# A change to a kernel

A Trainium2 kernel in Tile. Each change is traced through the code before it is run; then its result is given, and at the end why.

## The inputs

From the reference program:

~~~python
D_MODEL = 1024
BATCH = 1
SEQ = 512
DEPTH = 1
PLE_DIM = 256
GLA_HEADS = 4
GLA_DK = D_MODEL // 8
GLA_DV = D_MODEL // 4
GLA_GATE_RANK = 16
GLA_GATE_TAU = 16.0
GLA_CHUNK = 64
MOBA_HEADS = 8
MOBA_DH = D_MODEL // 8
MOBA_BLOCK = 256
MOBA_TOPK = 3
MOBA_QCHUNK = 32
D_FF = 4 * D_MODEL
EPS = 1e-6
IN_SPLITS = (
    GLA_HEADS * GLA_DK,
    GLA_HEADS * GLA_DK,
    GLA_HEADS * GLA_DV,
    GLA_GATE_RANK,
    GLA_HEADS * GLA_DV,
    MOBA_HEADS * MOBA_DH,
    MOBA_HEADS * MOBA_DH,
    MOBA_HEADS * MOBA_DH,
    D_MODEL,
    D_MODEL,
)
N_IN = sum(IN_SPLITS)
kernel_name = 'hybrid_gla_moba_gated_block'
_drawn_inputs = setup_inputs
def setup_inputs(seed: int = 0) -> dict:
    key = jax.random.key(seed)
    ks = jax.random.split(key, 20)
    def nrm(k, shape, fan_in, scale=1.0):
        return jax.random.normal(k, shape, jnp.float32) * (scale * fan_in ** -0.5)
    def gain(k, shape):
        return 1.0 + 0.05 * jax.random.normal(k, shape, jnp.float32)
    return {
        'x': jax.random.normal(ks[0], (BATCH, SEQ, D_MODEL), jnp.float32),
        'p': jax.random.normal(ks[1], (DEPTH, BATCH, SEQ, PLE_DIM), jnp.float32),
        'norm_mix': gain(ks[2], (DEPTH, D_MODEL)),
        'w_in': nrm(ks[3], (DEPTH, D_MODEL, N_IN), D_MODEL),
        'gla_gate_w2': nrm(ks[4], (DEPTH, GLA_GATE_RANK, GLA_HEADS * GLA_DK), GLA_GATE_RANK),
        'gla_gate_b': 0.1 * jax.random.normal(ks[5], (DEPTH, GLA_HEADS * GLA_DK), jnp.float32),
        'gla_out_norm': gain(ks[6], (DEPTH, GLA_HEADS, GLA_DV)),
        'moba_q_norm': gain(ks[7], (DEPTH, MOBA_DH)),
        'moba_k_norm': gain(ks[8], (DEPTH, MOBA_DH)),
        'w_branch_a': nrm(ks[9], (DEPTH, GLA_HEADS * GLA_DV, D_MODEL), GLA_HEADS * GLA_DV),
        'w_branch_b': nrm(ks[10], (DEPTH, MOBA_HEADS * MOBA_DH, D_MODEL), MOBA_HEADS * MOBA_DH),
        'w_out': nrm(ks[11], (DEPTH, D_MODEL, D_MODEL), D_MODEL, 0.5),
        'norm_mlp': gain(ks[12], (DEPTH, D_MODEL)),
        'w_up': nrm(ks[13], (DEPTH, D_MODEL, D_FF), D_MODEL),
        'w_down': nrm(ks[14], (DEPTH, D_FF, D_MODEL), D_FF, 0.5),
        'norm_ple': gain(ks[15], (DEPTH, D_MODEL)),
        'w_ple_gate': nrm(ks[16], (DEPTH, D_MODEL, D_MODEL), D_MODEL),
        'w_ple': nrm(ks[17], (DEPTH, PLE_DIM, D_MODEL), PLE_DIM, 0.5),
    }
def setup_inputs(seed=0):
    import zlib
    import numpy as np
    out = dict(_drawn_inputs(seed))
    spreads = {}
    factors = {'norm_mix': 3.034,
     'gla_gate_w2': 3.316,
     'gla_gate_b': 7.771,
     'gla_out_norm': 6.732,
     'moba_q_norm': 8.0,
     'moba_k_norm': 8.0,
     'norm_ple': 200.0,
     'norm_mlp': 7.497,
     'p': 5.672,
     'w_ple_gate': 8.0,
     'w_ple': 5.676}
    for name, (base, spread) in spreads.items():
        noise = np.random.default_rng([zlib.crc32(name.encode()), seed]).standard_normal(out[name].shape)
        drawn = base * np.exp(spread * noise) if base else spread * noise
        out[name] = __import__('jax').numpy.asarray(drawn.astype(out[name].dtype))
    for name, factor in factors.items():
        out[name] = (out[name] * factor).astype(out[name].dtype)
    return out
~~~

## The kernel

This version passes the check below.

~~~python
from contextlib import ExitStack
import concourse.bass as bass
import concourse.tile as tile
from concourse import mybir
from concourse._compat import with_exitstack
from concourse.masks import make_identity
F32 = mybir.dt.float32
F32R = mybir.dt.float32r
AF = mybir.ActivationFunctionType
ALU = mybir.AluOpType
PSUM = bass.MemoryType.PSUM
P = 128
T = 512
D = 1024
KT = D // P
NT = T // P
EPS = 1e-6
MH = 8
GH = 4
QSCALE = float(P) ** -0.5
C_MIX, C_MLP, C_PLE, C_ON, C_Q, C_K, C_B, NCOL = 0, 8, 16, 24, 32, 33, 34, 38
N_MQK, N_GQK, N_GR, N_GA, N_GB = 0, 16, 24, 32, 40
@with_exitstack
def kernel_body(ctx: ExitStack, tc: tile.TileContext, xT, pT, w_in, w_val, w_glr, w2, cols,
                      w_a, w_b, w_out, w_up, w_down, w_gate, w_ple, outT):
    nc = tc.nc
    const = ctx.enter_context(tc.tile_pool(name="const", bufs=1))
    big = ctx.enter_context(tc.tile_pool(name="big", bufs=1))
    wp = ctx.enter_context(tc.tile_pool(name="wp", bufs=3))
    tmp = ctx.enter_context(tc.tile_pool(name="tmp", bufs=2))
    accp = ctx.enter_context(tc.tile_pool(name="acc", bufs=2, space=PSUM))
    auxp = ctx.enter_context(tc.tile_pool(name="aux", bufs=6, space=PSUM))
    ctx.enter_context(tc.manual_schedule())
    uid = [0]
    def nm(s):
        uid[0] += 1
        return f"{s}_{uid[0]}"
    def f32(ap):
        return ap.bitcast(F32)
    def slot(tag, shape, dt=F32):
        return big.tile(shape, dt, tag=tag, name=nm(tag))
    ATT0 = 5
    NWARM = 8
    BUFS = {"e": 3, "s": 1}
    WHI, WLO = 5, 4
    def tt(tag, dt=F32):
        return tmp.tile([P, T], dt, tag=tag, name=nm(tag), bufs=BUFS.get(tag, 2))
    def bank(pool=auxp, tag="aux"):
        return pool.tile([P, T], F32, tag=tag, name=nm(tag))
    def c3(a):
        return a.rearrange("p (n c) -> p n c", c=P)
    V, A, G, PE = nc.vector, nc.scalar, nc.gpsimd, nc.tensor
    A.preload_act_table_set("natural_log_exp_and_others")
    col = const.tile([P, NCOL], F32, name="col")
    A.dma_start(out=col, in_=cols)
    def split(hi, lo, src, eng=None):
        A.activation(hi, src, AF.Copy)
        (eng or V).tensor_tensor(lo, src, f32(hi), ALU.subtract)
    def scaled_split(hi, lo, x, g):
        A.activation(hi, x, AF.Copy, scale=g)
        V.scalar_tensor_tensor(lo, x, g, f32(hi), ALU.mult, ALU.subtract)
    def mm3(ps, a, b, start=True, stop=True):
        PE.matmul(ps, a[0], b[0], start=start, stop=False)
        PE.matmul(ps, a[0], b[1], start=False, stop=False)
        PE.matmul(ps, a[1], b[0], start=False, stop=stop)
    jobs = []
    def spawn(gen, wait=0):
        jobs.append([gen, wait])
    def tick():
        due = []
        for j in list(jobs):
            if j[1] > 0:
                j[1] -= 1
            else:
                due.append(j)
        while due:
            again = []
            for j in due:
                try:
                    n = next(j[0])
                except StopIteration:
                    jobs.remove(j)
                    continue
                if n:
                    j[1] = n - 1
                else:
                    again.append(j)
            due = again
    def once(f):
        f()
        yield 1
    stream, raws, ready = [], [], []
    fetched = [0]
    def fetch():
        if fetched[0] < len(stream):
            src = stream[fetched[0]]
            fetched[0] += 1
            if src.shape[2] == 16:
                raw = wp.tile(list(src.shape), F32, tag="rawg", name=nm("rawg"), bufs=1)
                nc.sync.dma_start(out=raw, in_=src)
                raws.append((raw, None))
                return
            hi = wp.tile(list(src.shape), F32R, tag="whi", name=nm("whi"), bufs=WHI)
            G.dma_start(out=hi, in_=src)
            raws.append((hi, src))
    def halves(hi, lo, src, eng=None):
        A.activation(hi, src, AF.Copy)
        yield 0
        (eng or V).tensor_tensor(lo, src, f32(hi), ALU.subtract)
    def low_rank(g1, g2, raw):
        g1, g2 = (g.rearrange("p k (n c) -> p k n c", c=16) for g in (g1, g2))
        for i in range(0, 8, 2):
            A.activation(g1[:, :, i], raw, AF.Copy)
            A.activation(g2[:, :, i], raw, AF.Copy)
        yield 0
        for i in range(0, 8, 2):
            V.tensor_tensor(g1[:, :, i + 1], raw, f32(g1[:, :, i]), ALU.subtract)
            V.tensor_scalar(g2[:, :, i + 1], raw, 0.0, None, ALU.mult)
    def lower_half(hi, lo, src):
        A.activation(lo, f32(hi), AF.Copy, scale=-1.0)
        yield 0
        G.dma_start(out=lo, in_=src, accum_op=ALU.add)
    def convert():
        if raws:
            x, src = raws.pop(0)
            lo = wp.tile([P, KT, P] if src is None else list(src.shape), F32R, tag="wlo",
                         name=nm("wlo"), bufs=WLO)
            if src is None:
                hi = wp.tile([P, KT, P], F32R, tag="whi", name=nm("whi"), bufs=WHI)
                job = low_rank(hi, lo, x)
            else:
                hi = x
                job = lower_half(hi, lo, src)
            ready.append((hi, lo))
            jobs.insert(0, [job, 0])
            fetch()
    def gemm_fm(n, act, evac, nu=1):
        for i in range(n):
            ps = bank(accp, "acc")
            for u in range(nu):
                w = ready.pop(0)
                for half in range(2):
                    for k in range(4 * half, 4 * half + 4):
                        mm3(ps, (w[0][:, k], w[1][:, k]), act(8 * u + k),
                            u == 0 and k == 0, u == nu - 1 and k == KT - 1)
                    if half:
                        convert()
                    tick()
            evac(i, ps)
    def gemm_tm(act, evac, first=None):
        ps = [bank(accp, "acc"), bank(accp, "acc"), bank(), bank()]
        for u in range(4):
            w = first(u) if first else ready.pop(0)
            order = [(k, m) for k in range(2) for m in range(NT)]
            if u == 3:
                order = [(k, m) for m in range(NT) for k in range(2)]
            for j, (k, m) in enumerate(order):
                a = act(2 * u + k)
                ms = slice(m * P, (m + 1) * P)
                mm3(ps[m], (a[0][:, ms], a[1][:, ms]), (w[0][:, k], w[1][:, k]),
                    u == 0 and k == 0, u == 3 and k == 1)
                if j == 3 or j == 7:
                    if j == 7:
                        convert()
                    tick()
                if u == 3 and k == 1:
                    evac(m, ps[m])
    def kt_of(hi, lo):
        return lambda k: (hi[:, k], lo[:, k])
    for g in range(2):
        for u in range(4):
            stream.append(w_val[g, u])
    for i in range(N_GQK):
        stream.append(w_in[i, 0])
    stream.append(w_glr)
    for g in range(2, 4):
        for u in range(4):
            stream.append(w_val[g, u])
    for i in range(N_GQK, N_GB):
        stream.append(w_in[i, 0])
        if i == N_GA + 7:
            stream += [w_a[j, 0] for j in range(8)]
    stream += [w_in[N_GB + j, 0] for j in range(8)]
    stream += [w_b[j, 0] for j in range(8)] + [w_out[j, 0] for j in range(8)]
    for half in range(2):
        stream += [w_up[16 * half + j, 0] for j in range(16)]
        stream += [w_down[j, 2 * half + u] for j in range(8) for u in range(2)]
    stream += [w_ple[0]] + [w_gate[j, 0] for j in range(8)] + [w_ple[1]]
    ident = const.tile([P, P], F32, name="ident")
    make_identity(nc, ident)
    onef = const.tile([P, P], F32, name="onef")
    G.memset(onef, 1.0)
    ones = {}
    for n in (D, P, 256):
        ones[n] = const.tile([P, P], F32R, name=f"ones{n}")
        V.tensor_scalar(ones[n], onef, 1.0 / n, None, ALU.mult)
    pre = bank()
    for _ in range(NWARM):
        PE.matmul(pre, ones[P], ones[P].rearrange("p (o c) -> p o c", o=1).to_broadcast([P, NT, P]),
                  start=True, stop=True)
    epsc = const.tile([P, 1], F32, name="epsc")
    V.memset(epsc, EPS)
    dist = const.tile([P, T], F32, name="dist")
    G.iota(dist, pattern=[[-1, T]], base=T - P, channel_multiplier=1,
           allow_small_or_imprecise_dtypes=True)
    G.affine_select(dist, dist, pattern=[[-1, T]], compare_op=ALU.is_ge, fill=1e36,
                    base=T - P, channel_multiplier=1)
    gq = const.tile([P, 1], F32, name="gq")
    gk = const.tile([P, 1], F32, name="gk")
    gon = const.tile([P, 8], F32, name="gon")
    def gains():
        V.tensor_scalar(gq, col[:, C_Q:C_Q + 1], 0.5 * QSCALE, None, ALU.mult)
        V.tensor_scalar(gk, col[:, C_K:C_K + 1], -0.5, None, ALU.mult)
        V.tensor_scalar(gon, col[:, C_ON:C_ON + 8], -0.5, None, ALU.mult)
    def mean_sq(sh, sl, n):
        ps = bank()
        PE.matmul(ps, ones[n], sh, start=True, stop=False)
        PE.matmul(ps, ones[n], sl, start=False, stop=True)
        return ps
    def rsqrt_m2(ps):
        y, w = tt("y"), tt("w")
        A.activation(y, ps, AF.Ln, bias=epsc)
        A.activation(y, y, AF.Exp, scale=-0.5)
        A.activation(w, y, AF.Square)
        yield 0
        V.scalar_tensor_tensor(w, ps, EPS, w, ALU.add, ALU.mult)
        V.scalar_tensor_tensor(y, w, -3.0, y, ALU.add, ALU.mult)
        return y
    def norm_end(r, s):
        sh, sl = tt("qh", F32R), tt("ql", F32R)
        split(sh, sl, s)
        yield 1
        ps = mean_sq(sh, sl, D)
        yield 1
        y = yield from rsqrt_m2(ps)
        V.tensor_scalar(r, y, -0.5, None, ALU.mult)
    def add_square(s, x, k):
        if k == 0:
            A.activation(s, x, AF.Square)
        else:
            q = tt("q2")
            A.activation(q, x, AF.Square)
            V.tensor_tensor(s, s, q, ALU.add)
    x0 = slot("a6", [P, KT, T])
    h_hi = slot("a0", [P, KT, T], F32R)
    h_lo = slot("a1", [P, KT, T], F32R)
    h = kt_of(h_hi, h_lo)
    R = const.tile([P, T], F32, tag="R", name="R0")
    rtok = const.tile([P, NT], F32, name="rtok")
    def load_x(k):
        nc.sync.dma_start(out=x0[:, k], in_=xT[:, k])
    first_w = []
    for u in range(2):
        raw = slot(f"c{u}", [P, 2, 512])
        hi = wp.tile([P, 2, 512], F32R, tag="whi", name=nm("whi"), bufs=WHI)
        lo = wp.tile([P, 2, 512], F32R, tag="wlo", name=nm("wlo"), bufs=WLO)
        for k in range(2):
            nc.sync.dma_start(out=raw[:, k], in_=stream[u][:, k])
            load_x(2 * u + k)
        first_w.append((raw, hi, lo))
    fetched[0] = 2
    load_x(4)
    load_x(5)
    fetch()
    load_x(6)
    load_x(7)
    def split_x(k):
        scaled_split(h_hi[:, k], h_lo[:, k], x0[:, k], col[:, C_MIX + k:C_MIX + k + 1])
    def split_first(u, k):
        raw, hi, lo = first_w[u]
        split(hi[:, k], lo[:, k], raw[:, k])
        split_x(2 * u + k)
    split_first(0, 0)
    split_first(0, 1)
    def first(u):
        if u == 0:
            split_first(1, 0)
            split_first(1, 1)
            fetch()
            return first_w[0][1:]
        if u == 1:
            split_x(4)
            split_x(5)
            return first_w[1][1:]
        if u == 2:
            split_x(6)
            split_x(7)
            gains()
        return ready.pop(0)
    def first_norm():
        s = tt("s")
        for k in range(KT):
            add_square(s, x0[:, k], k)
            if k % 2:
                yield 1
        yield from norm_end(R, s)
        yield 1
        pt = bank()
        for i in range(NT):
            PE.transpose(pt[:, i * P:(i + 1) * P], R[:, i * P:(i + 1) * P], ident)
        yield 1
        V.tensor_copy(rtok, c3(pt)[:, :, 0])
        yield 4
        for i in range(NT):
            V.tensor_scalar(v[:, i], v[:, i], rtok[:, i:i + 1], None, ALU.mult)
            yield 1
    v = slot("a2", [P, NT, D])
    def v_evac(g):
        def f(m, ps):
            A.activation(v[:, m, g * T:(g + 1) * T], ps, AF.Copy)
        return f
    spawn(first_norm(), 6)
    gemm_tm(h, v_evac(0), first)
    gemm_tm(h, v_evac(1))
    ob_hi = slot("a4", [P, KT, T], F32R)
    ob_lo = slot("a5", [P, KT, T], F32R)
    qk = {}
    def qk_norm(hd, e, g, i):
        q2, sh, sl = tt("q2"), tt("qh", F32R), tt("ql", F32R)
        A.activation(q2, e, AF.Square)
        A.activation(sh, q2, AF.Copy)
        yield 0
        G.tensor_tensor(sl, q2, f32(sh), ALU.subtract)
        yield 1
        ps = mean_sq(sh, sl, P)
        yield 1
        y = yield from rsqrt_m2(ps)
        V.scalar_tensor_tensor(y, e, g, y, ALU.mult, ALU.mult)
        yield 1
        if i == 0:
            qk[hd] = slot(f"c{hd % 2}", [P, 4, T], F32R)
        yield from halves(qk[hd][:, i], qk[hd][:, i + 1], y, G)
    def qk_evac(i, ps):
        hd, isk = i // 2, i % 2
        e = tt("e")
        V.tensor_tensor(e, ps, R, ALU.mult)
        spawn(qk_norm(hd, e, gk if isk else gq, 2 * isk))
        if isk:
            spawn(attention(hd), ATT0)
    def attention(hd):
        qh, ql, kh, kl = (qk[hd][:, i] for i in range(4))
        ali = tt("s")
        V.tensor_scalar(ali, dist, 2.0 ** -(hd + 1), None, ALU.mult)
        vs = slot(f"v{hd % 2}", [P, 2, NT, P], F32R)
        split(vs[:, 0], vs[:, 1], v[:, :, hd * P:(hd + 1) * P], G)
        def score(i, ps, c):
            n = (i + 1) * P
            qs = slice(i * P, n)
            mm3(ps[:, c:c + n], (qh[:, qs], ql[:, qs]), (kh[:, :n], kl[:, :n]))
            return ps[:, c:c + n]
        def lower(i, sc):
            n = (i + 1) * P
            t = p[:, i, :n]
            mn = tmp.tile([P, 1], F32, tag="mn", name=nm("mn"), bufs=4)
            sm = tmp.tile([P, 1], F32, tag="sm", name=nm("sm"), bufs=4)
            V.tensor_tensor_reduce(t, sc, ali[:, T - n:], 1.0, 3e38, ALU.add, ALU.min, mn)
            return t, mn, sm
        def soften(t, mn, sm):
            A.activation(t, t, AF.Exp, bias=mn, scale=-1.0, accum_out=sm)
        def normalise(t, mn, sm):
            V.reciprocal(sm, sm)
            V.tensor_scalar(t, t, sm, None, ALU.mult)
        b0, b1 = bank(), bank()
        s3 = score(3, b0, 0)
        s2 = score(2, b1, 0)
        s0 = score(0, b1, 3 * P)
        yield 1
        p = slot(f"c{2 + hd % 2}", [P, NT, T])
        ts = [lower(*z) for z in ((3, s3), (2, s2), (0, s0))]
        b0 = bank()
        s1 = score(1, b0, 0)
        yield 0
        for t in ts:
            soften(*t)
        yield 1
        t1 = lower(1, s1)
        for t in ts:
            normalise(*t)
        yield 0
        soften(*t1)
        yield 1
        normalise(*t1)
        yield 1
        def turn(b, ps, c):
            for i in range(b, NT):
                PE.transpose(ps[:, c + (i - b) * P:c + (i - b + 1) * P], p[:, i, b * P:(b + 1) * P], ident)
            return ps[:, c:c + (NT - b) * P]
        b0, b1 = bank(), bank()
        p0 = turn(0, b0, 0)
        p1 = turn(1, b1, 0)
        p3 = turn(3, b1, 3 * P)
        yield 1
        pt = slot("a6", [P, 2 * NT, T], F32R)
        pth, ptl = pt[:, :NT], pt[:, NT:]
        for b, x in ((0, p0), (1, p1), (3, p3)):
            A.activation(pth[:, b, b * P:], x, AF.Copy)
        b0 = bank()
        p2 = turn(2, b0, 0)
        yield 0
        for b, x in ((0, p0), (1, p1), (3, p3)):
            V.tensor_tensor(ptl[:, b, b * P:], x, f32(pth[:, b, b * P:]), ALU.subtract)
        yield 1
        yield from halves(pth[:, 2, 2 * P:], ptl[:, 2, 2 * P:], p2)
        yield 1
        po = bank()
        for b in range(NT):
            s = slice(b * P, T)
            mm3(po[:, s], (vs[:, 0, b], vs[:, 1, b]), (pth[:, b, s], ptl[:, b, s]), b == 0, b == NT - 1)
        yield 1
        yield from halves(ob_hi[:, hd], ob_lo[:, hd], po)
    def load_w2():
        nonlocal w2s
        raw, w2s = tt("q2"), tt("qh", F32R)
        nc.sync.dma_start(out=raw, in_=w2)
        yield 3
        A.activation(w2s, raw, AF.Copy)
        yield 0
        V.tensor_tensor(w2s[64:96], raw[64:96], f32(w2s[64:96]), ALU.subtract)
    w2s = None
    spawn(load_w2(), 24)
    gemm_fm(16, h, qk_evac)
    ps = bank(accp, "acc")
    w = ready.pop(0)
    for half in range(2):
        for k in range(4 * half, 4 * half + 4):
            PE.matmul(ps, w[0][:, k], h_hi[:, k], start=k == 0, stop=False)
            PE.matmul(ps, w[1][:, k], h_lo[:, k], start=False, stop=k == KT - 1)
        if half:
            convert()
        tick()
    glf, glr = tt("e"), tt("ql", F32R)
    V.tensor_tensor(glf, ps, R, ALU.mult)
    def split_glr():
        A.activation(glr, glf, AF.Copy)
        yield 0
        V.tensor_tensor(glr[32:64], glf[32:64], f32(glr[32:64]), ALU.subtract)
    spawn(split_glr())
    gates = {}
    gv = aTs = Ss = None
    def gla_gate(hd):
        pz = bank()
        PE.matmul(pz, w2s[:, hd * P:(hd + 1) * P], glr, start=True, stop=True)
        yield 1
        E = slot(f"c{hd}", [P, 4, T])
        eq, ek, ei, el = (E[:, i] for i in range(4))
        B, dd, ls = ei, ek, eq
        bc = col[:, C_B + hd:C_B + hd + 1]
        A.activation(ls, pz, AF.Abs, bias=bc)
        V.tensor_scalar(el, pz, bc, 0.0, ALU.add, ALU.min)
        A.activation(ls, ls, AF.Exp, scale=-1.0)
        A.activation(ls, ls, AF.Ln, bias=1.0)
        yield 1
        V.tensor_tensor(el, el, ls, ALU.subtract)
        for c in range(NT):
            s = slice(c * P, (c + 1) * P)
            V.tensor_tensor_scan(B[:, s], onef, el[:, s], 0.0, ALU.mult, ALU.add)
        yield 1
        B3 = c3(B)
        V.tensor_tensor(c3(dd), B3, B3[:, :, P // 2 - 1:P // 2].to_broadcast([P, NT, P]), ALU.subtract)
        V.tensor_tensor(c3(el), B3, B3[:, :, P - 1:P].to_broadcast([P, NT, P]), ALU.subtract)
        yield 1
        it = 1.0 / 16.0
        A.activation(eq, dd, AF.Exp, scale=it)
        A.activation(ek, dd, AF.Exp, scale=-it)
        A.activation(ei, B, AF.Exp, scale=it)
        A.activation(el, el, AF.Exp, scale=-it)
        dec = tmp.tile([P, NT, 1], F32, tag="dec", name=nm("dec"), bufs=4)
        V.tensor_copy(dec, c3(ei)[:, :, P - 1:P])
        gates[hd] = E, dec
    def gates_job():
        for hd in range(GH):
            spawn(gla_gate(hd))
            yield 2
    def gv_evac(g):
        def f(m, ps):
            nonlocal gv
            if gv is None:
                gv = slot("a2", [P, NT, D])
            dst = gv[:, m, g * T:(g + 1) * T]
            if m % 2:
                V.tensor_scalar(dst, ps, rtok[:, m:m + 1], None, ALU.mult)
            else:
                A.activation(dst, ps, AF.Copy, scale=rtok[:, m:m + 1])
        return f
    def gla_evac(i, ps):
        hd, isk = i // 2, i % 2
        E = gates[hd][0]
        e = tt("e")
        a, b = (E[:, 1], E[:, 3]) if isk else (E[:, 0], E[:, 2])
        V.scalar_tensor_tensor(e, ps, 1.0 if isk else QSCALE, R, ALU.mult, ALU.mult)
        V.tensor_tensor(a, a, e, ALU.mult)
        G.tensor_tensor(b, b, e, ALU.mult)
        if isk:
            spawn(gla(hd), 1)
    def gla(hd):
        E, dec = gates[hd]
        qx, kx, qi, kl = (E[:, i] for i in range(4))
        nonlocal aTs, Ss
        if aTs is None:
            aTs, Ss = slot("v0", [P, 2, T]), slot("v1", [P, NT - 1, 256])
        aT = aTs[:, hd % 2]
        pa = bank()
        for c in range(NT):
            s = slice(c * P, (c + 1) * P)
            PE.matmul(pa[:, s], kx[:, s], qx[:, s], start=True, stop=True)
        pt = bank()
        for c in range(NT - 1):
            s = slice(c * P, (c + 1) * P)
            PE.transpose(pt[:, s], kl[:, s], ident)
        yield 1
        A.activation(aT, pa, AF.Copy)
        yield 0
        G.affine_select(c3(aT), c3(aT), pattern=[[0, NT], [1, P]], compare_op=ALU.is_ge, fill=0.0,
                        base=0, channel_multiplier=-1)
        klt = tt("s")
        n = (NT - 1) * P
        A.activation(klt[:, :n], pt[:, :n], AF.Copy)
        yield 1
        pk = [bank(), bank()]
        kv = []
        for c in range(NT - 1):
            kv.append(pk[c // 2][:, (c % 2) * 256:(c % 2 + 1) * 256])
            PE.matmul(kv[c], klt[:, c * P:(c + 1) * P], gv[:, c, hd * 256:(hd + 1) * 256],
                      start=True, stop=True)
        yield 1
        S = [Ss[:, c] for c in range(NT - 1)]
        A.activation(S[0], kv[0], AF.Copy)
        for c in range(1, NT - 1):
            V.scalar_tensor_tensor(S[c], S[c - 1], dec[:, c], kv[c], ALU.mult, ALU.add)
        yield 1
        po = []
        for e in range(2):
            po.append(bank())
            for c in range(NT):
                s = slice(c * P, (c + 1) * P)
                PE.matmul(po[e][:, s], gv[:, c, hd * 256 + e * P:hd * 256 + (e + 1) * P],
                          aT[:, s], start=True, stop=c == 0)
                if c:
                    PE.matmul(po[e][:, s], S[c - 1][:, e * P:(e + 1) * P], qi[:, s],
                              start=False, stop=True)
            yield 1
        s0, s1 = tt("q2"), tt("q2")
        A.activation(s0, po[0], AF.Square)
        A.activation(s1, po[1], AF.Square)
        for e in range(2):
            A.activation(o[:, 2 * hd + e], po[e], AF.Copy)
        yield 0
        V.tensor_tensor(s0, s0, s1, ALU.add)
        yield 1
        sh, sl = tt("qh", F32R), tt("ql", F32R)
        yield from halves(sh, sl, s0)
        yield 1
        ps = mean_sq(sh, sl, 256)
        yield 1
        y = yield from rsqrt_m2(ps)
        for e in range(2):
            i = 2 * hd + e
            V.scalar_tensor_tensor(o[:, i], o[:, i], gon[:, i:i + 1], y, ALU.mult, ALU.mult)
    o = slot("a6", [P, KT, T])
    spawn(gates_job(), 1)
    for g in range(2):
        gemm_tm(h, gv_evac(g))
    gemm_fm(8, h, gla_evac)
    oa = [None, None]
    def gr_evac(i, ps):
        e = tt("e")
        V.tensor_tensor(e, ps, R, ALU.mult)
        def rest():
            yield 1
            if oa[i // 4] is None:
                oa[i // 4] = [slot(t, [P, 4, T], F32R) for t in (("c0", "c1"), ("c2", "c3"))[i // 4]]
            y = tt("y")
            A.activation(y, e, AF.Sigmoid)
            yield 0
            V.tensor_tensor(y, y, e, ALU.mult)
            V.tensor_tensor(y, y, o[:, i], ALU.mult)
            yield 1
            hi, lo = oa[i // 4]
            yield from halves(hi[:, i % 4], lo[:, i % 4], y)
        spawn(rest())
    gemm_fm(8, h, gr_evac)
    def gate(box):
        def f(i, ps):
            if not box:
                box.append(slot("a2", [P, KT, T]))
            s = box[0][:, i]
            V.tensor_tensor(s, ps, R, ALU.mult)
            A.activation(s, s, AF.Sigmoid)
        return f
    ga, gb, yp = [], [], []
    def branch_a(i, ps):
        if not yp:
            yp.append(slot("a6", [P, KT, T]))
        V.tensor_tensor(yp[0][:, i], ps, ga[0][:, i], ALU.mult)
    gemm_fm(8, h, gate(ga))
    gemm_fm(8, lambda k: (oa[k // 4][0][:, k % 4], oa[k // 4][1][:, k % 4]), branch_a)
    x1h = [slot(f"c{g}", [P, 4, T]) for g in range(2)]
    for g in range(2):
        nc.sync.dma_start(out=x1h[g], in_=xT[:, 4 * g:4 * g + 4])
    x1 = [x1h[i // 4][:, i % 4] for i in range(KT)]
    gemm_fm(8, h, gate(gb))
    y_hi = slot("a0", [P, KT, T], F32R)
    y_lo = slot("a1", [P, KT, T], F32R)
    def branch_b(i, ps):
        e = tt("e")
        V.tensor_tensor(e, ps, gb[0][:, i], ALU.mult)
        V.tensor_tensor(e, e, yp[0][:, i], ALU.add)
        split(y_hi[:, i], y_lo[:, i], e)
    gemm_fm(8, kt_of(ob_hi, ob_lo), branch_b)
    h2_hi = slot("a4", [P, KT, T], F32R)
    h2_lo = slot("a5", [P, KT, T], F32R)
    R1 = const.tile([P, T], F32, tag="R", name="R1")
    s1 = tt("s")
    def out_evac(i, ps):
        V.tensor_tensor(x1[i], ps, x1[i], ALU.add)
        scaled_split(h2_hi[:, i], h2_lo[:, i], x1[i], col[:, C_MLP + i:C_MLP + i + 1])
        add_square(s1, x1[i], i)
        if i == KT - 1:
            spawn(norm_end(R1, s1))
    gemm_fm(8, kt_of(y_hi, y_lo), out_evac)
    h3_hi = h3_lo = s2 = R2 = None
    for half in range(2):
        ff = [slot(t, [P, KT, T], F32R) for t in ("a0", "a1", "a2", "a6")]
        def ff_of(k, ff=ff):
            return ff[2 * (k // 8)][:, k % 8], ff[2 * (k // 8) + 1][:, k % 8]
        def up_evac(i, ps, half=half, ff_of=ff_of):
            e = tt("e")
            if half or i:
                V.scalar_tensor_tensor(e, ps, 0.0, R1, ALU.max, ALU.mult)
            else:
                A.activation(e, ps, AF.Relu)
            def rest():
                if not half and not i:
                    yield 2
                    V.tensor_tensor(e, e, R1, ALU.mult)
                A.activation(e, e, AF.Square)
                split(*ff_of(i), e)
            spawn(rest())
        def down_evac(i, ps, half=half):
            nonlocal h3_hi, h3_lo, s2, R2
            V.tensor_tensor(x1[i], ps, x1[i], ALU.add)
            if not half:
                return
            if i == 0:
                h3_hi = slot("a4", [P, KT, T], F32R)
                h3_lo = slot("a5", [P, KT, T], F32R)
                R2 = const.tile([P, T], F32, tag="R", name="R2")
                s2 = tt("s")
            scaled_split(h3_hi[:, i], h3_lo[:, i], x1[i], col[:, C_PLE + i:C_PLE + i + 1])
            add_square(s2, x1[i], i)
            if i == KT - 1:
                spawn(norm_end(R2, s2))
        gemm_fm(16, kt_of(h2_hi, h2_lo), up_evac)
        gemm_fm(8, ff_of, down_evac, nu=2)
        if not half:
            p_raw = slot("c2", [P, 2, T])
            p_hl = slot("c3", [P, 4, T], F32R)
            nc.sync.dma_start(out=p_raw, in_=pT)
            spawn(once(lambda: split(p_hl[:, :2], p_hl[:, 2:], p_raw)), 12)
    mid = slot("a0", [P, KT, T])
    def gemm_ple(evac, n=4):
        w = ready.pop(0)
        for i in range(n):
            ps = bank(accp, "acc")
            ms = slice(i * P, (i + 1) * P)
            for k in range(2):
                mm3(ps, (w[0][:, k, ms], w[1][:, k, ms]), (p_hl[:, k], p_hl[:, 2 + k]), k == 0, k == 1)
            if i == 3:
                convert()
            if i % 2:
                tick()
            evac(i, ps)
        return w
    def finish(i, e):
        V.tensor_tensor(e, e, x1[i], ALU.add)
        nc.sync.dma_start(out=outT[i * P:(i + 1) * P], in_=e)
    def ple0(i, ps):
        A.activation(mid[:, i], ps, AF.Copy)
    def ple_gate(i, ps):
        e = tt("e") if i < 4 else mid[:, i]
        V.tensor_tensor(e, ps, R2, ALU.mult)
        A.activation(e, e, AF.Sigmoid)
        def rest():
            V.tensor_tensor(e, e, mid[:, i], ALU.mult)
            finish(i, e)
        if i < 4:
            spawn(once(rest))
    def ple1(i, ps):
        e = mid[:, 4 + i]
        V.tensor_tensor(e, e, ps, ALU.mult)
        finish(4 + i, e)
    def ple_last(w):
        for c in range(2):
            s = slice(c * 256, (c + 1) * 256)
            ps = bank(accp, "acc")
            ms = slice(3 * P, 4 * P)
            for k in range(2):
                mm3(ps[:, :256], (w[0][:, k, ms], w[1][:, k, ms]), (p_hl[:, k, s], p_hl[:, 2 + k, s]),
                    k == 0, k == 1)
            e = mid[:, KT - 1, s]
            V.tensor_tensor(e, e, ps[:, :256], ALU.mult)
            V.tensor_tensor(e, e, x1[KT - 1][:, s], ALU.add)
            nc.sync.dma_start(out=outT[(KT - 1) * P:, s], in_=e)
    gemm_ple(ple0)
    gemm_fm(8, kt_of(h3_hi, h3_lo), ple_gate)
    ple_last(gemm_ple(ple1, 3))
def _columns(w):
    import numpy as np
    K, N = w.shape
    return np.ascontiguousarray(w.reshape(K // D, KT, P, N // P, P).transpose(3, 0, 2, 1, 4))
def _rows(w):
    import numpy as np
    K, N = w.shape
    return np.ascontiguousarray(w.reshape(K // 256, 2, P, N // T, T).transpose(3, 0, 2, 1, 4))
def kernel(**inputs):
    import numpy as np
    import concourse.bacc as bacc
    from concourse.bass_utils import run_bass_kernel_spmd
    a = {k: np.asarray(v) for k, v in inputs.items()}
    def kt(m):
        return np.ascontiguousarray(m.reshape(-1, P, m.shape[1]).transpose(1, 0, 2))
    w = a["w_in"][0]
    blocks = []
    for q, k, n in ((3088, 4112, MH), (0, 512, GH)):
        for hd in range(n):
            blocks += [w[:, q + P * hd:q + P * (hd + 1)], w[:, k + P * hd:k + P * (hd + 1)]]
    blocks += [w[:, 2064:3088], w[:, 6160:8208]]
    def vec(m):
        return m.reshape(-1, P).T
    arrays = {
        "xT": kt(a["x"][0].T),
        "pT": kt(a["p"][0, 0].T),
        "w_in": _columns(np.concatenate(blocks, axis=1)),
        "w_val": _rows(np.concatenate([w[:, 5136:6160], w[:, 1024:2048]], axis=1)),
        "w_glr": kt(w[:, 2048:2064]),
        "w2": np.concatenate([a["gla_gate_w2"][0]] * 6 + [np.zeros((32, T), np.float32)]),
        "cols": np.ascontiguousarray(np.concatenate(
            [vec(a["norm_mix"][0]), vec(a["norm_mlp"][0]), vec(a["norm_ple"][0]),
             vec(a["gla_out_norm"][0]), vec(a["moba_q_norm"][0]), vec(a["moba_k_norm"][0]),
             vec(a["gla_gate_b"][0])], axis=1)),
        "w_a": _columns(a["w_branch_a"][0]),
        "w_b": _columns(a["w_branch_b"][0]),
        "w_out": _columns(a["w_out"][0]),
        "w_up": _columns(a["w_up"][0]),
        "w_down": _columns(a["w_down"][0]),
        "w_gate": _columns(a["w_ple_gate"][0]),
        "w_ple": _rows(a["w_ple"][0])[:, 0],
    }
    nc = bacc.Bacc("TRN2", target_bir_lowering=False, num_devices=1)
    args = [nc.dram_tensor(f"in_{n}_dram", m.shape, F32, kind="ExternalInput").ap()
            for n, m in arrays.items()]
    args.append(nc.dram_tensor("out_0_dram", (D, T), F32, kind="ExternalOutput").ap())
    with tile.TileContext(nc) as tc:
        kernel_body(tc, *args)
    r = run_bass_kernel_spmd(nc, [{f"in_{n}_dram": m for n, m in arrays.items()}], core_ids=[0])
    return np.ascontiguousarray(r.results[0]["out_0_dram"].T).reshape(1, T, D)
~~~

## The check

Each version is built for the chip and then run in the instruction-level simulator with its race detector on. The run must end, and the outputs must be finite and agree with the reference within bounds. A version can fail by a data race, a semaphore race, a deadlock, NaN or inf, wrong values, a read of memory that it has not written, or a refusal by the build. The simulator fills memory that was never written with NaN and refuses most reads of bytes that still belong to an earlier tile. Tile gives a tile its slot at its first write; tiles of one tag take their slots in the order in which the code first writes them, while other ready work may be reordered; a deadlock over slots is found when the kernel is built.

## Change 1, to the kernel above

~~~diff
--- before.py
+++ after.py
@@ -259,11 +259,10 @@
             load_x(2 * u + k)
         first_w.append((raw, hi, lo))
     fetched[0] = 2
-    load_x(4)
-    load_x(5)
-    fetch()
-    load_x(6)
-    load_x(7)
+    for k in range(4, KT):
+        load_x(k)
+    for _ in range(3):
+        fetch()
     def split_x(k):
         scaled_split(h_hi[:, k], h_lo[:, k], x0[:, k], col[:, C_MIX + k:C_MIX + k + 1])
     def split_first(u, k):
@@ -276,11 +275,11 @@
         if u == 0:
             split_first(1, 0)
             split_first(1, 1)
-            fetch()
             return first_w[0][1:]
         if u == 1:
             split_x(4)
             split_x(5)
+            convert()
             return first_w[1][1:]
         if u == 2:
             split_x(6)
~~~

### Trace

1. The hunks.
 - Hunk 1: x0 loads 4 to 7 are issued together on the sync queue, then three `fetch()` calls. Touches `stream`, `raws`, tag `whi` (5 slots), the G queue.
 - Hunk 2: `first(0)` loses `fetch()`.
 - Hunk 2: `first(1)` gains `convert()`, touching `raws`, `ready`, tags `wlo` (4 slots) and `whi`, and the front of `jobs`.

2. x0 loads. `load_x(k)` writes `x0[:, k]` for k = 4..7, each once, and `split_x(4)` and later read them afterwards. Every byte still has a writer. This closes.

3. Counts. `first_w` holds tiles 0 and 1; the three fetches take 2, 3, 4, so `whi` is full with five. At the end of tile 0, `convert()` pops 2 and fetches 5, which reuses tile 0's slot after its matmuls were written. `first(1)` pops 3 and fetches 6. The end of tile 1 pops 4 and fetches 7. From there the end of tile u pops 3+u and fetches 6+u. Before the change it popped 2+u and fetched 4+u.

4. Does `whi` still have room? Fetch 6+u takes the slot of tile u+1, whose matmuls are written later (before: tile u-1). In `first(1)`, `G.dma_start(out=hi, in_=src)` for tile 6 must wait for tile 1's matmuls. Those need `first_w[1]` and h parts 2 and 3, made by A and V. Nothing on G stands before them, so this wait alone can end.

5. `wlo`: the low half of 3+u takes the slot of tile u-1, already read. The accumulating DMA for 3+u sits behind fetch 6+u on G, hence behind tile u+1, and is needed only at tile u+3. No cycle.

6. Other G work behind a blocked fetch. `qk_norm` writes `sl` on G at the tick in the middle of tile i+1; `mean_sq` follows at the tick after its second half. The blocking fetch waits for that same tile, whose matmuls precede `mean_sq`. The G half of `halves` lands at the end of tile i+2 and `score` after tile i+3. These also close.

7. The special tile is `w_glr`, stream index 8 + 16 = 24. Its fetch writes `rawg`, not `whi`; its `whi` tile is first written by `low_rank` on A: `A.activation(g1[:, :, i], raw, AF.Copy)`. Index 24 is popped at the end of tile 21, which is i = 13 of `gemm_fm(16, h, qk_evac)`.

8. Slots there. First-write order is 0..23, 25 (end of tile 19), 26 (20), 27 (21), then glr in the tick after the end of tile 21, because `convert()` calls `fetch()` before that tick. Thus glr is write number 27 from zero and reuses number 22, tile 22. Its matmuls are not yet written. Before the change glr was popped at the end of tile 22, was write 26 and reused tile 21: free.

9. Does A hold something tile 22 needs meanwhile? `jobs.insert(0, [job, 0])` puts `low_rank` first in that tick, so later A work in it stands behind the blocked activation. Take `attention(3)`, spawned after i = 7, tile 15, with wait 5. Tick 1 is the middle of tile 16; tick 6, the scores, is the end of tile 18. Tick 10, the first `turn` calls, is the end of tile 20; tick 11, with `p2`, the middle of 21. Tick 12, the end of 21, runs `halves(pth[:, 2, 2 * P:], ...)`: an A copy, then a V subtract. Tick 13, the middle of tile 22, writes the `po` matmuls.

10. The PE order is tile 22 first half, `po` matmuls, tile 22 second half. `po` reads `pth` block 2, written by the A copy behind `low_rank`. `low_rank` waits for the release of tile 22's `hi`, which needs the second half, behind `po`. The Trainium skill says ScalarE's queue is strict FIFO and that matmuls start and complete in program order; only weight loads are pulled ahead. The cycle is closed on A and PE.

11. Could ordering free it? The body enters `tc.manual_schedule()`, and the glr write is first in its tick, so keeping the written order on each engine keeps the cycle. Moving the A copy and the V subtract after it ahead of `low_rank`, or the second half ahead of `po`, would break it.

12. Weighing: data movement, the `wlo` slots and the early G waits hold. The `whi` tag is one tile too deep, and the glr tile turns that into a cyclic wait at tile 22. The forecast is a deadlock, most likely found at build.

Verdict before the run: it deadlocks (chance of passing: 8 in 100).

### Result

The version deadlocked.

~~~text
DeadlockException: Deadlock detected!
Tile whi_281_1497 (needed by I-1500, InstActivation from kernel.py::113) is waiting for a slot of tag 'whi' of pool 'wp' (bufs=5); all of that tag's slots are held by whi_172_1017, whi_199_1124, whi_239_1309, whi_254_1390, whi_282_1498.
If the tiles on a line above must be live at the same time, raise bufs= for their tag or give some of them another tag.
  line 752, in kernel: with tile.TileContext(nc) as tc:
~~~

## Trying a fix

Step 8 found it: whi_281, first written by I-1500's activation, is the `w_glr` tile. The five listed holders fill `bufs=5`, one fewer than the deeper fetch needs. `WHI` must be 6; one `wlo` slot can pay for it.

~~~diff
--- before.py
+++ after.py
@@ -43,5 +43,5 @@
     NWARM = 8
     BUFS = {"e": 3, "s": 1}
-    WHI, WLO = 5, 4
+    WHI, WLO = 6, 3
     def tt(tag, dt=F32):
         return tmp.tile([P, T], dt, tag=tag, name=nm(tag), bufs=BUFS.get(tag, 2))
~~~

After tile u the live `whi` tiles are u+1 to u+6, exactly six, also when `low_rank` writes at tile 21. The low half of 3+u takes the slot of tile u, whose matmuls are already written, so three `wlo` slots suffice. Both tags use 4 KiB slots, so total space is unchanged. The risk is that neither tag has slack, notably if the late glr write shifts slot reuse; that seems small. Chance of passing: 90 in 100.

The patched version passed the check.

The run confirms that six `whi` and three `wlo` slots pass the check; it was not run on a chip. The patch cures the fault and keeps every changed line, giving up one `wlo` slot of slack. "WHI must be 6" is false: five slots fit one fetch less ahead. "exactly six" is false after tile 0 and tiles 18 to 20, where five are live, and at the end of the kernel, where the stream has run out and fewer are live. No other place needs mending.

## Why change 1 failed

The deciding rule is that a tag whose slots are all held serves a new tile only when an earlier one can be released, and here that release stands behind the write that waits for it. It comes from Tile's slot allocation and from the order in which each engine takes its work. Before the change `w_glr` was popped one tile later and fewer fetches were ahead, so tile 21's slot was free.

On a chip. The build stops while the instructions are being ordered, so no program exists and nothing reaches a chip.

The trace in hindsight. Steps 8 to 10 decided it. One detail of step 8 is false: the first-write order does not begin 0, 1, because `split_first` writes the `hi` tiles 0 and 1 only after the three fetches have written 2, 3 and 4. The order is 2, 3, 4, 0, 1 and then 5 onward, which leaves the count at the glr tile unchanged. Step 4's "Fetch 6+u takes the slot of tile u+1" is false for u = 18 to 21: fetch 24 writes `rawg`, and fetches 25, 26 and 27 find the slots of tiles 19, 20 and 21 free, so that the deferred glr write is the one that needs tile 22's slot. The printed holders match step 8's state. The result settles that the deadlock comes at the glr write and that the fetches from 6 to 27 that write `whi` obtained slots. The path through `po` is read from the code; the message does not name it. The patched version passed with one more `whi` slot, which agrees with step 12's "one tile too deep".

To carry over. When a prefetch is deepened, recount a shared tag's slots by first write rather than by creation, above all where one tile is written by a deferred job on an in-order engine. Then check whether releasing the slot it needs depends on work queued behind that write.
